# A change to a kernel

A Trainium2 kernel in Tile for eight cores. Each change is traced through the code before it is run; then its result is given, and at the end why.

## The inputs

From the reference program:

~~~python
D_MODEL = 1024
BATCH = 1
SEQ = 1024
DEPTH = 1
HEAD_DIM = 64
ROPE_THETA = 10000.0
NORM_EPS = 1e-6
NEG_INF = -1e30
BIG = 1e4
NSA_HEADS = 8
NSA_KV_HEADS = 2
NSA_GROUP = NSA_HEADS // NSA_KV_HEADS
CMP_BLOCK = 32
CMP_STRIDE = 16
CMP_HIDDEN = 256
SLC_BLOCK = 64
SLC_TOPN = 8
SLC_LOCAL = 2
WINDOW = 512
NSA_QCHUNK = 64
DSA_HEADS = 8
IDX_HEADS = 4
IDX_DIM = 64
DSA_TOPK_MAX = 256
DSA_QCHUNK = 128
D_FF = -(-8 * D_MODEL // (3 * 256)) * 256
IN_SPLIT = (
    NSA_HEADS * HEAD_DIM,
    NSA_KV_HEADS * HEAD_DIM,
    NSA_KV_HEADS * HEAD_DIM,
    NSA_KV_HEADS * HEAD_DIM,
    NSA_KV_HEADS * HEAD_DIM,
    NSA_KV_HEADS * HEAD_DIM,
    NSA_KV_HEADS * HEAD_DIM,
    3 * NSA_HEADS,
    DSA_HEADS * HEAD_DIM,
    HEAD_DIM,
    HEAD_DIM,
    IDX_HEADS * IDX_DIM,
    IDX_DIM,
    IDX_HEADS,
    2 * D_MODEL,
)
D_IN = sum(IN_SPLIT)
kernel_name = 'hybrid_nsa_dsa_gated_block'
_drawn_inputs = setup_float32
def setup_float32(seed: int = 0) -> dict:
    key = jax.random.key(0)
    ks = jax.random.split(key, 17)
    f32 = jnp.float32
    def w(k, shape, fan_in):
        return jax.random.normal(k, shape, f32) * fan_in ** -0.5
    def gain(k, shape):
        return 1.0 + 0.05 * jax.random.normal(k, shape, f32)
    return {
        'x': jax.random.normal(ks[0], (BATCH, SEQ, D_MODEL), f32),
        'norm_mix': gain(ks[1], (DEPTH, D_MODEL)),
        'w_in': w(ks[2], (DEPTH, D_MODEL, D_IN), D_MODEL),
        'cmp_pos_k': 0.1 * jax.random.normal(ks[3], (DEPTH, CMP_BLOCK, HEAD_DIM), f32),
        'cmp_w1_k': w(ks[4], (DEPTH, CMP_BLOCK * HEAD_DIM, CMP_HIDDEN), CMP_BLOCK * HEAD_DIM),
        'cmp_w2_k': w(ks[5], (DEPTH, CMP_HIDDEN, HEAD_DIM), CMP_HIDDEN),
        'cmp_pos_v': 0.1 * jax.random.normal(ks[6], (DEPTH, CMP_BLOCK, HEAD_DIM), f32),
        'cmp_w1_v': w(ks[7], (DEPTH, CMP_BLOCK * HEAD_DIM, CMP_HIDDEN), CMP_BLOCK * HEAD_DIM),
        'cmp_w2_v': w(ks[8], (DEPTH, CMP_HIDDEN, HEAD_DIM), CMP_HIDDEN),
        'w_branch_nsa': w(ks[9], (DEPTH, NSA_HEADS * HEAD_DIM, D_MODEL), NSA_HEADS * HEAD_DIM),
        'w_branch_dsa': w(ks[10], (DEPTH, DSA_HEADS * HEAD_DIM, D_MODEL), DSA_HEADS * HEAD_DIM),
        'w_out': w(ks[11], (DEPTH, D_MODEL, D_MODEL), D_MODEL),
        'norm_ffn': gain(ks[12], (DEPTH, D_MODEL)),
        'w_gate': w(ks[13], (DEPTH, D_MODEL, D_FF), D_MODEL),
        'w_up': w(ks[14], (DEPTH, D_MODEL, D_FF), D_MODEL),
        'w_down': w(ks[15], (DEPTH, D_FF, D_MODEL), D_FF),
        'norm_final': gain(ks[16], (D_MODEL,)),
    }
def setup_float32(seed=0):
    import zlib
    import numpy as np
    out = dict(_drawn_inputs(seed))
    spreads = {}
    factors = {'norm_mix': 3.323, 'cmp_pos_k': 8.0, 'cmp_pos_v': 3.856, 'norm_ffn': 3.703}
    for name, (base, spread) in spreads.items():
        noise = np.random.default_rng([zlib.crc32(name.encode()), seed]).standard_normal(out[name].shape)
        drawn = base * np.exp(spread * noise) if base else spread * noise
        out[name] = __import__('jax').numpy.asarray(drawn.astype(out[name].dtype))
    for name, factor in factors.items():
        out[name] = (out[name] * factor).astype(out[name].dtype)
    return out
def setup_inputs():
    return {k: jnp.asarray(v).astype(jnp.bfloat16) for k, v in setup_float32(0).items()}
~~~

## The kernel

This version passes the check below. Parts that the changes do not touch are left out, as marked.

~~~python
import ml_dtypes
import numpy as np
from concourse import bass, mybir
F32 = mybir.dt.float32
F16 = mybir.dt.float16
BF = mybir.dt.bfloat16
U16 = mybir.dt.uint16
I32 = mybir.dt.int32
AF = mybir.ActivationFunctionType
OP = mybir.AluOpType
AX = mybir.AxisListType
NEG = -30000.0
S = 1024
TOPK = 256
def input_shard_spec():
    return {}
def _tables():
    half = 32
    inv = (10000.0 ** (-np.arange(half, dtype=np.float32) / half)).astype(np.float32)
    ang = np.arange(S, dtype=np.float32)[:, None] * inv[None, :]
    cs = np.concatenate([np.cos(ang), np.sin(ang), -np.sin(ang)], axis=1).astype(np.float32)
    t = np.arange(S)[:, None]
    k = np.arange(S)[None, :]
    qtok = np.array([256 * j + 32 * r + i for r in range(8) for j in range(4) for i in range(32)])
    cneg = np.where(k <= t, 0.0, -4.0)[qtok].astype(np.float16)
    n = np.arange(64)[None, :]
    cm = np.where((n * 16 + 31 <= t) & (n < 63), 0.0, -1e30)[qtok].astype(np.float32)
    anyv = (np.arange(S) >= 31)[qtok].astype(np.float32)[:, None]
    j = np.arange(16)[None, :]
    cur = t // 64
    forced = (j == 0) | ((cur - j >= 0) & (cur - j < 2))
    adm = j <= cur
    keep = (adm & ~forced).astype(np.float32)
    add = np.where(~adm, -1e30, np.where(forced, 1e4, 0.0)).astype(np.float32)
    hmr = np.tile((np.arange(4)[None, :] == (np.arange(128) // 32)[:, None]).astype(np.float32), (8, 1))
    io8 = np.tile(np.arange(1, 9, dtype=np.float32)[None, :], (1024, 1))
# ... lines 37 to 62 left out
    c16 = np.concatenate([ident, e4.reshape(128, 512), par.reshape(128, 128), pick.reshape(128, 128)], axis=1)
    return cs, small.astype(np.float32), cneg, c16, kst.reshape(512, S), qst
def kernel(tc, ins, outs):
    nc = tc.nc
    pe, dve, act, pool, sp = nc.tensor, nc.vector, nc.scalar, nc.gpsimd, nc.sync
    cs_np, small_np, cneg_np, c16_np, kst_np, qst_np = _tables()
    d_cs = nc.inline_tensor(cs_np, name="tab_cs")
# ... lines 70 to 77 left out
    P_ = tc.tile_pool(name="persist", bufs=1)
    W_ = tc.tile_pool(name="wts", bufs=9)
    PS_ = tc.tile_pool(name="ps", bufs=1, space=bass.MemoryType.PSUM)
    AT = tc.tile_pool(name="att", bufs=1, side="right")
    with P_ as sb, W_ as wp, PS_ as ps:
        at = AT.__enter__()
        EP = tc.tile_pool(name="early", bufs=1)
        tp = EP.__enter__()
# ... lines 86 to 88 left out
        def wload(view, shape, wp=wp):
            t = wp.tile([128, 4096], BF, name="w", tag="w")
            n = shape[0] * shape[1]
            v = t[:, 0:n].rearrange("p (k c) -> p k c", k=shape[0])
            hk = shape[0] // 2
            for a, b in ((0, hk), (hk, shape[0])):
                d = sp.dma_start(out=v[:, a:b, :], in_=view[:, a:b, :])
                if len(wq) >= 2:
                    tc.add_manual_dep(d.ins, wq[-2].ins.name, dep, reason="pace")
                wq.append(d)
            return v
        def big(name="big"):
            return ps.tile([128, 1024], F32, name=name, tag="big", bufs=2)
        def bank(name="st"):
            return ps.tile([128, 512], F32, name=name, tag="st", bufs=3)
        def trb(shape, dt=F16, name="tr"):
            return ps.tile(shape, dt, name=name, tag="st", bufs=3)
        def bc(ap, axis, shape):
            return ap.unsqueeze(axis).to_broadcast(shape)
        xk = tp.tile([128, 1024], BF, name="xk", tag="a1")
        xq = sb.tile([128, 1024], BF, name="xq")
        sp.dma_start(out=xk[:], in_=x[bass.ds(pid * 128, 128), :])
        gmix = tp.tile([128, 1024], BF, name="gmix", tag="a2")
# ... lines 112 to 114 left out
        c16 = sb.tile([128, 896], F16, name="c16")
        sp.dma_start(out=c16[:], in_=d_c16[:, :])
        csk = tp.tile([128, 96], F32, name="csk")
        sp.dma_start(out=csk[:], in_=d_cs[bass.ds(pid * 128, 128), :])
        small = sb.tile([128, 205], F32, name="small")
        cneg = at.tile([128, 1024], F16, name="cneg")
        r2 = at.tile([128, 8, 640], F16, name="r2")
        qall = at.tile([128, 6, 512], F16, name="qall")
        qtail = at.tile([128, 2, 256], F16, name="qtail")
# ... lines 124 to 133 left out
        eps = sb.tile([128, 1], F32, name="eps")
        pool.memset(eps[:], 1e-6)
        warm0 = sb.tile([128, 1], F32, name="warm0")
        act.activation(out=warm0[:], in_=eps[:], func=AF.Sqrt)
        def wcols(a, b):
            return w_in.rearrange("(k p) c -> p k c", p=128)[:, :, a:b]
        wI = wload(wcols(1816, 2268), (8, 452))
        sp.dma_start(out=small[:], in_=d_small[bass.ds(pid * 128, 128), :])
# ... lines 142 to 149 left out
        for c in range(6):
            sp.dma_start(out=qall[64:128, c, :], in_=d_qst[:, 0:512] if c < 4 else d_qst[:, 1024:1536])
        for c in range(2):
            sp.dma_start(out=qtail[64:128, c, :], in_=d_qst[:, 512:768])
# ... lines 154 to 157 left out
        w2 = tp.tile([128, 2, 2, 64], BF, name="w2")
        post = tp.tile([128, 2, 16], BF, name="post")
        for a, n in enumerate(("k", "v")):
            pool.dma_start(out=w2[:, a, :, :], in_=ins["cmp_w2_" + n][0].rearrange("(c p) d -> p c d", p=128))
            with nc.allow_non_contiguous_dma(reason="4 KB") if hasattr(nc, "allow_non_contiguous_dma") else _null():
                pool.dma_start(out=post[:, a, :], in_=ins["cmp_pos_" + n][0].rearrange("(l two) d -> (two d) l", two=2))
        def rsqrt_(ss, tag, newton):
            y = tp.tile([128, 4], F32, name="rs_y", tag=tag + "y")
            act.activation(out=y[:, 0:1], in_=ss, func=AF.Sqrt, scale=1.0 / 1024, bias=eps[:, 0:1])
            dve.reciprocal(out=y[:, 1:2], in_=y[:, 0:1])
            if not newton:
                return y[:, 1:2]
            v = tp.tile([128, 1], F32, name="rs_v", tag=tag + "v")
            dve.tensor_scalar(out=v[:], in0=ss, scalar1=1.0 / 1024, scalar2=1e-6, op0=OP.mult, op1=OP.add)
            dve.scalar_tensor_tensor(out=y[:, 2:3], in0=y[:, 1:2], scalar=v[:, 0:1], in1=y[:, 1:2], op0=OP.mult, op1=OP.mult)
            dve.tensor_scalar(out=y[:, 2:3], in0=y[:, 2:3], scalar1=-0.5, scalar2=1.5, op0=OP.mult, op1=OP.add)
            dve.tensor_tensor(out=y[:, 3:4], in0=y[:, 2:3], in1=y[:, 1:2], op=OP.mult)
            return y[:, 3:4]
        def mm(out, terms, first=True, last=True):
            n = len(terms)
            for i, (l, r_) in enumerate(terms):
                pe.matmul(out, lhsT=l, rhs=r_, start=(first and i == 0), stop=(last and i == n - 1), skip_group_check=True)
        def rope(dst, z, cs, nh, eng=None, after=None):
            dve = eng or nc.vector
            t2 = tp.tile([128, 8, 64], F32, name="ropet", tag="xT1k" if eng else "ropet", bufs=1)
            c = bc(cs[:, 0:32], 1, [128, nh, 32])
            s_ = bc(cs[:, 32:64], 1, [128, nh, 32])
            m = bc(cs[:, 64:96], 1, [128, nh, 32])
            i0 = dve.tensor_tensor(out=dst[:, :, 0:32], in0=z[:, :, 0:32], in1=c, op=OP.mult)
            if after is not None:
                tc.add_manual_dep(i0.ins, after.ins.name, nosync, reason="order")
            dve.tensor_tensor(out=dst[:, :, 32:64], in0=z[:, :, 32:64], in1=c, op=OP.mult)
            dve.tensor_tensor(out=t2[:, 0:nh, 0:32], in0=z[:, :, 32:64], in1=m, op=OP.mult)
            dve.tensor_tensor(out=t2[:, 0:nh, 32:64], in0=z[:, :, 0:32], in1=s_, op=OP.mult)
            dve.tensor_tensor(out=dst, in0=dst, in1=t2[:, 0:nh, :], op=OP.add)
        MS = tc.manual_schedule(engines={mybir.EngineType.PE, mybir.EngineType.Activation, mybir.EngineType.DVE})
        MS.__enter__()
        sums, gained, his, los = {}, {}, {}, {}
        T = {}
        def n_sum(tag, xsrc):
            junk = tp.tile([128, 1024], BF, name="junk", tag="junk")
            sums[tag] = tp.tile([128, 1], F32, name="ss", tag=tag + "ss")
            act.activation(out=junk[:], in_=xsrc, func=AF.Square, accum_out=sums[tag][:])
        def n_gain(tag, xsrc):
            gained[tag] = tp.tile([128, 1024], F32, name="xg", tag="rl", bufs=2)
            dve.tensor_tensor(out=gained[tag][:], in0=xsrc, in1=gmix[:], op=OP.mult)
        def n_hi(tag, r):
            his[tag] = tp.tile([128, 1024], F16, name="hi", tag="xhi" + tag)
            act.activation(out=his[tag][:], in_=gained[tag][:], func=AF.Copy, scale=r)
        def n_lo(tag, r):
            los[tag] = tp.tile([128, 1024], F16, name="lo", tag="xlo" + tag)
            dve.scalar_tensor_tensor(out=los[tag][:], in0=gained[tag][:], scalar=r, in1=his[tag][:], op0=OP.mult, op1=OP.subtract)
        def n_T(src, a, tag, copy):
            pt = ps.tile([128, 8, 128], F16, name="xT", tag="st", bufs=3)
            for k in range(8):
                pe.transpose(out=pt[:, k, :], in_=src[:, 128 * k:128 * k + 128], identity=ident)
            d = tp.tile([128, 8, 128], F16, name="xT%d%s" % (a, tag), tag="xT%d%s" % (a, tag))
            copy(out=d[:], in_=pt[:])
            return d
        rk = tp.tile([128, 8, 64], F32, name="rk", tag="a3")
        sendi = tp.tile([128, 128], F16, name="sendi")
        send1 = tp.tile([128, 384], F16, name="send1")
        send2 = tp.tile([64, 5, 128], F16, name="send2")
        send3 = tp.tile([128, 5, 65], F16, name="send3")
        pool.memset(send3[:, :, 64:65], 1.0)
        ri = at.tile([128, 8, 128], F16, name="ri")
        r1 = tp.tile([128, 8, 384], F16, name="r1")
        r3 = at.tile([128, 8, 325], F16, name="r3")
        CC = tc.collective(replica_groups=[list(range(8))], shared_outs=[ri[:], r1[:], r2[0:64, :, :], r3[:]], sems=4)
# ... lines 227 to 244 left out
        ikp = tp.tile([128, 2, 64], F16, name="ikp")
# ... lines 246 to 256 left out
        zk = bank("zk")
        mm(zk[:, 0:256], [(kh[:, k, :], wK0[:, k, 0:256]) for k in range(8)], last=False)
        mm(zk[:, 0:128], [(kl[:, k, :], wK0[:, k, 0:128]) for k in range(8)], first=False)
        riq = tp.tile([128, 8, 64], F32, name="riq", tag="rq", bufs=2)
        rope(riq[:, 0:4, :], zi[:, 0:256].rearrange("p (h d) -> p h d", d=64), csq, 4)
        iq3 = tp.tile([128, 4, 4, 64], F16, name="iq3")
# ... lines 263 to 266 left out
        iw = tp.tile([128, 4], F32, name="iw")
        dve.tensor_copy(out=iw[:], in_=zg[:, 0:4])
        iqT = tp.tile([128, 4, 128], F16, name="iqT")
        iqL = tp.tile([128, 4, 128], F16, name="iqL")
# ... lines 271 to 275 left out
        kcp = tp.tile([128, 6, 64], F16, name="kcp")
# ... lines 277 to 298 left out
        k16 = tp.tile([128, 5, 64], F16, name="k16")
# ... lines 300 to 302 left out
        score = at.tile([128, 1024], F32, name="score")
        def index_mm(h):
            pi = big("pi")
            for c in range(2):
                mm(pi[:, 512 * c:512 * c + 512], [(iqT[:, h, :], ikT[:, 4 * c:4 * c + 4, :]), (iqL[:, h, :], ikT[:, 4 * c:4 * c + 4, :])])
            rl = tp.tile([128, 1024], F32, name="rl", tag="rl", bufs=2)
            act.activation(out=rl[:], in_=pi[:], func=AF.Relu)
            if h == 0:
                dve.tensor_scalar(out=score[:], in0=rl[:], scalar1=iw[:, 0:1], scalar2=None, op0=OP.mult)
            else:
                dve.scalar_tensor_tensor(out=score[:], in0=rl[:], scalar=iw[:, h:h + 1], in1=score[:], op0=OP.mult, op1=OP.add)
        index_mm(0)
# ... lines 315 to 327 left out
        cc.wait_inc(s3, 16, acquire=[r3[:]])
        CC.__exit__(None, None, None)
        kT = r2[:].rearrange("p r (c t) -> p c r t", c=5)
        V = r3[:].rearrange("p r (c d) -> p r c d", c=5)
        ROUNDS = 12
        ra = at.tile([128, 1], F32, name="ra")
        sn = at.tile([128, 1024], F32, name="sn")
        s16 = at.tile([128, 1024], F16, name="s16")
        nbs = [at.tile([128, 1], F32, name="nb", tag="nb", bufs=2)]
        pool.memset(nbs[0][:], 0.0)
        nr = iter(range(ROUNDS))
        def normalise_scores():
            dve.tensor_reduce(out=ra[:], in_=score[:], axis=AX.X, op=OP.max, apply_absolute_value=True)
            dve.tensor_scalar(out=ra[:], in0=ra[:], scalar1=1e-30, scalar2=None, op0=OP.max)
            dve.reciprocal(out=ra[:], in_=ra[:])
            dve.scalar_tensor_tensor(out=sn[:], in0=score[:], scalar=ra[:, 0:1], in1=cneg, op0=OP.mult, op1=OP.add)
            act.copy(out=s16[:], in_=sn[:])
        def rnd():
            k = next(nr)
            step = 2.0 ** -(k + 1)
            sj = at.tile([128, 1024], F16, name="sj", tag="sj")
            cnt = at.tile([128, 1], F32, name="cnt", tag="cnt", bufs=2)
            act.activation(out=sj[:], in_=s16[:], func=AF.Sign, bias=nbs[-1][:, 0:1], accum_out=cnt[:])
            d_ = at.tile([128, 1], F32, name="dl", tag="dl", bufs=2)
            pool.tensor_scalar(out=d_[:], in0=cnt[:], scalar1=float(2 * TOPK - S), scalar2=-2.0 * step, op0=OP.is_ge, op1=OP.mult)
            n_ = at.tile([128, 1], F32, name="nb", tag="nb", bufs=2)
            pool.tensor_scalar(out=n_[:], in0=d_[:], scalar1=step, scalar2=nbs[-1][:, 0:1], op0=OP.add, op1=OP.add)
            nbs.append(n_)
        zq_ = tp.tile([128, 1024], F16, name="zeq", tag="a1")
        zr = tp.tile([128, 1024], F16, name="zrank", tag="a2")
        n0 = at.tile([128, 1], F32, name="n0")
        def zeros_0():
            dve.tensor_scalar(out=zq_[:], in0=sn[:], scalar1=0.0, scalar2=None, op0=OP.is_equal)
        def zeros_a():
            dve.tensor_tensor_scan(out=zr[:], data0=zq_[:], data1=zq_[:], initial=0.0, op0=OP.add, op1=OP.max)
        def zeros_b():
            zj = tp.tile([128, 1024], F16, name="zj", tag="junk")
            dve.tensor_scalar(out=zj[:], in0=sn[:], scalar1=0.0, scalar2=0.0, op0=OP.is_gt, op1=OP.add, accum_out=n0[:])
            dve.tensor_scalar(out=n0[:], in0=n0[:], scalar1=-1.0, scalar2=float(TOPK), op0=OP.mult, op1=OP.add)
            dve.scalar_tensor_tensor(out=zq_[:], in0=zr[:], scalar=n0[:, 0:1], in1=zq_[:], op0=OP.is_gt, op1=OP.mult)
            dve.scalar_tensor_tensor(out=sn[:], in0=zq_[:], scalar=-4.0, in1=sn[:], op0=OP.mult, op1=OP.add)
        KO = [0, 256, 768, 1536, 2560]
        KD = at.tile([128, 2560], F16, name="KD")
        pool.memset(KD[64:96, :], 0.0)
        pool.memset(KD[64:65, :], 1.0)
        for j in range(4):
            pool.dma_start(out=KD[0:64, KO[j]:KO[j + 1]].rearrange("p (r t) -> p r t", t=128), in_=kT[0:64, 4, 0:2 * (j + 1), :])
        def topk():
            hi_ = at.tile([128, 1], F32, name="hi_")
            dve.tensor_scalar(out=hi_[:], in0=nbs[-1][:], scalar1=-1.0, scalar2=2.0 ** -ROUNDS, op0=OP.mult, op1=OP.add)
            zk_ = at.tile([128, 1024], F16, name="zk_")
            need = at.tile([128, 1], F32, name="need")
            dve.tensor_scalar(out=zk_[:], in0=s16[:], scalar1=hi_[:, 0:1], scalar2=0.0, op0=OP.is_gt, op1=OP.add, accum_out=need[:])
            dve.scalar_tensor_tensor(out=score[:], in0=zk_[:], scalar=-8.0, in1=sn[:], op0=OP.mult, op1=OP.add)
            t8 = at.tile([128, 8], F32, name="t8")
            dve.max(out=t8[:], in_=score[:])
            dve.tensor_scalar(out=need[:], in0=need[:], scalar1=-1.0, scalar2=float(TOPK), op0=OP.mult, op1=OP.add)
            dve.tensor_scalar(out=need[:], in0=need[:], scalar1=8.0, scalar2=None, op0=OP.min)
            o8 = at.tile([128, 8], F32, name="o8")
            th = at.tile([128, 1], F32, name="th")
            dve.scalar_tensor_tensor(out=o8[:], in0=iota8, scalar=need[:, 0:1], in1=t8[:], op0=OP.is_equal, op1=OP.mult, accum_out=th[:])
            dve.tensor_scalar(out=th[:], in0=th[:], scalar1=-2.0, scalar2=None, op0=OP.max)
            for j in range(4):
                a, b = 32 * j, 32 * j + 32
                dve.tensor_scalar(out=KD[96:128, KO[j]:KO[j + 1]], in0=sn[a:b, 0:256 * (j + 1)], scalar1=th[a:b, 0:1], scalar2=None, op0=OP.is_lt)
        zqs, q16s, rqs = {}, {}, {}
        qFh = tp.tile([64, 8, 128], F16, name="qFh")
        qFl = tp.tile([64, 8, 128], F16, name="qFl")
        qlo = tp.tile([128, 8, 64], F16, name="qlo")
        def q_mm(name, terms):
            zqs[name] = bank("zq" + name)
            mm(zqs[name][:], terms)
        def q_rope(name):
            rqs[name] = tp.tile([128, 8, 64], F32, name="rq", tag="rq", bufs=2)
            rope(rqs[name][:], zqs[name][:].rearrange("p (h d) -> p h d", d=64), csq, 8)
            q16s[name] = tp.tile([128, 8, 64], F16, name="q16", tag="q16", bufs=2)
            dve.tensor_copy(out=q16s[name][:], in_=rqs[name][:])
        def q_rope_pool(name):
            zs = tp.tile([128, 8, 64], F32, name="zs", tag="xT0k")
            act.copy(out=zs[:].rearrange("p h d -> p (h d)"), in_=zqs[name][:])
            rqs[name] = tp.tile([128, 8, 64], F32, name="rq", tag="rq", bufs=2)
            rope(rqs[name][:], zs[:], csq, 8, eng=pool)
            q16s[name] = tp.tile([128, 8, 64], F16, name="q16", tag="q16", bufs=2)
            pool.tensor_copy(out=q16s[name][:], in_=rqs[name][:])
        def q_turn(src):
            pt = trb([64, 8, 128], name="pt")
            for h in range(8):
                pe.transpose(out=pt[:, h, :], in_=src[:, h, :], identity=ident)
            return pt
        def q_out(pt, c, g):
            act.copy(out=qall[0:64, c + g, :].rearrange("p (j h i) -> p h j i", j=4, h=4),
                     in_=pt[:, 4 * g:4 * g + 4, :].rearrange("p h (j i) -> p h j i", j=4))
        th_a = tp.tile([128, 24], F32, name="th_a")
        ga = tp.tile([128, 24], F16, name="ga")
        ga32 = tp.tile([128, 24], F32, name="ga32")
        gtmp = tp.tile([128, 24, 4], F32, name="gtmp")
        gsel = at.tile([128, 4, 3, 2], F32, name="gsel")
        zgs = []
        def gate_0():
            zgs.append(trb([128, 24], F32, name="zga"))
            mm(zgs[0][:], [(qh[:, k, :], wK1[:, k, 256:280]) for k in range(8)])
        def gate_a():
            act.activation(out=th_a[:], in_=ga32[:], func=AF.Tanh, scale=0.5)
            dve.tensor_scalar(out=ga[:], in0=th_a[:], scalar1=0.5, scalar2=0.5, op0=OP.mult, op1=OP.add)
        def gate_b():
            pg = trb([128, 4, 24], F32, name="pg")
            for j in range(4):
                pe.matmul(pg[:, j, :], lhsT=E4[:, 128 * j:128 * j + 128], rhs=ga[:], start=True, stop=True, skip_group_check=True)
            dve.tensor_tensor(out=gtmp[:], in0=pg[:].rearrange("p j (a h) -> p (j a) h", h=4), in1=bc(hm, 1, [128, 24, 4]), op=OP.mult)
            dve.tensor_reduce(out=gsel[:].rearrange("p j b g -> p (j b g)"), in_=gtmp[:], axis=AX.X, op=OP.add)
        sg = sb.tile([128, 2048], F16, name="sg")
        pgms = {}
        def gm(c):
            pgms[c] = bank("pgm")
            mm(pgms[c][:], [(qh[:, k, :], wG[c][:, k, :]) for k in range(8)])
        def gm_out(c):
            act.activation(out=sg[:, 512 * c:512 * c + 512], in_=pgms[c][:], func=AF.Tanh, scale=0.5)
        phs, pbs, bias = {}, {}, {}
        gel = tp.tile([128, 4, 128], F32, name="gel", tag="a3")
        g16 = tp.tile([128, 4, 128], F16, name="g16")
        glo = tp.tile([128, 2, 128], F16, name="glo")
        def c_bias(a):
            pb = ps.tile([128, 4], F32, name="pb", tag="o", bufs=1)
            for hc in range(2):
                mm(pb[:, hc:hc + 1], [(w1[a][:, l, 128 * hc:128 * hc + 128], post[:, a, l:l + 1]) for l in range(16)])
            bias[a] = tp.tile([128, 2], F32, name="bias%d" % a)
            pbs[a] = pb
        def c_bias_out(a):
            dve.tensor_copy(out=bias[a][:], in_=pbs[a][:, 0:2])
        def c_mm(a, hc):
            if hc == 0:
                phs[a] = bank("ph")
            terms = [(l, c0) for l in range(16) for c0 in ((0, 2) if a == 0 else (4,))]
            for i, (l, c0) in enumerate(terms):
                o = phs[a][:, 256 * hc:256 * hc + 256].rearrange("p (g n) -> p g n", g=2)[:, :, (1 if l < 8 else 0):(65 if l < 8 else 64)]
                mv = r1[:].rearrange("p r (c m e) -> p c r m e", c=6, e=8)[:, c0:c0 + 2, :, :, l % 8]
                pe.matmul(o.rearrange("p g (r m) -> p g r m", r=8), lhsT=w1[a][:, l, 128 * hc:128 * hc + 128], rhs=mv,
                          start=(i == 0), stop=(i == len(terms) - 1), skip_group_check=True)
        def c_gelu(a):
            for hc in range(2):
                act.activation(out=gel[:, 2 * a + hc, 0:126].rearrange("p (g n) -> p g n", g=2),
                               in_=phs[a][:, 256 * hc:256 * hc + 256].rearrange("p (g n) -> p g n", g=2)[:, :, 1:64],
                               func=AF.Gelu_apprx_tanh, bias=bias[a][:, hc:hc + 1])
        def c_round(a):
            dve.tensor_copy(out=g16[:, 2 * a:2 * a + 2, 0:126], in_=gel[:, 2 * a:2 * a + 2, 0:126])
            if a == 0:
                dve.tensor_tensor(out=glo[:, :, 0:126], in0=gel[:, 0:2, 0:126], in1=g16[:, 0:2, 0:126], op=OP.subtract)
        kch = tp.tile([64, 2, 64], F16, name="kch")
        kcl = tp.tile([64, 2, 64], F16, name="kcl")
        pool.memset(kch[:], 0.0)
        pool.memset(kcl[:], 0.0)
        vcs = tp.tile([64, 2, 64], F16, name="vcs")
        def c_keys():
            pkc = trb([64, 512], F32, name="pkc")
            mm(pkc[:, 0:126], [(w2[:, 0, hc, :], s_[:, hc, 0:126]) for hc in range(2) for s_ in (g16, glo)])
            pk_ = pkc[:, 0:126].rearrange("p (g n) -> p g n", g=2)
            dve.tensor_copy(out=kch[:, :, 0:63], in_=pk_)
            dve.tensor_tensor(out=kcl[:, :, 0:63], in0=pk_, in1=kch[:, :, 0:63], op=OP.subtract)
        def c_values():
            pvc = trb([64, 128], F32, name="pvc")
            for g in range(2):
                mm(pvc[0:63, 64 * g:64 + 64 * g], [(g16[:, 2 + hc, 63 * g:63 * g + 63], w2[:, 1, hc, :]) for hc in range(2)])
            act.copy(out=vcs[0:63, :, :], in_=pvc[0:63, :].rearrange("p (g d) -> p g d", g=2))
        sc = tp.tile([128, 8, 64], F32, name="sc", tag="xT0k")
        mxc = tp.tile([128, 8], F32, name="mxc")
        ec = tp.tile([128, 8, 64], F32, name="ec", tag="xT1k")
        zc = tp.tile([128, 8], F32, name="zc")
        pc16 = tp.tile([128, 8, 64], F16, name="pc16")
        pcs = tp.tile([128, 2, 64], F32, name="pcs")
        bs = tp.tile([128, 2, 16], F32, name="bs")
        selb = tp.tile([128, 2, 16], F32, name="selb")
        m8 = tp.tile([128, 2, 8], F32, name="m8")
        sadd = tp.tile([128, 2, 64], F16, name="sadd")
        pool.memset(sadd[:], 0.0)
        acc = at.tile([128, 2, 4, 64], F32, name="acc")
        pT = tp.tile([64, 2, 512], F16, name="pT", tag="xhik")
        pos = []
        def cmp_scores():
            psc = bank("psc")
            for h in range(8):
                g = h // 4
                mm(psc[:, 64 * h:64 * h + 64], [(qFh[:, h, :], kch[:, g, :]), (qFl[:, h, :], kch[:, g, :]), (qFh[:, h, :], kcl[:, g, :])])
            dve.tensor_tensor(out=sc[:], in0=psc[:].rearrange("p (h n) -> p h n", h=8), in1=bc(cmask, 1, [128, 8, 64]), op=OP.add)
            dve.tensor_reduce(out=mxc[:], in_=sc[:], axis=AX.X, op=OP.max)
            dve.tensor_tensor(out=sc[:], in0=sc[:], in1=bc(mxc[:], 2, [128, 8, 64]), op=OP.subtract)
        def cmp_exp():
            act.activation(out=ec[:], in_=sc[:], func=AF.Exp, scale=0.125)
        def cmp_probs():
            dve.tensor_reduce(out=zc[:], in_=ec[:], axis=AX.X, op=OP.add)
            dve.reciprocal(out=zc[:], in_=zc[:])
            dve.tensor_scalar(out=zc[:], in0=zc[:], scalar1=anyv, scalar2=None, op0=OP.mult)
            dve.tensor_tensor(out=ec[:], in0=ec[:], in1=bc(zc[:], 2, [128, 8, 64]), op=OP.mult)
            for g in range(2):
                dve.tensor_reduce(out=pcs[:, g, :], in_=ec[:, 4 * g:4 * g + 4, :].rearrange("p h n -> p n h"), axis=AX.X, op=OP.add)
            dve.tensor_reduce(out=bs[:], in_=pcs[:].rearrange("p g (j f) -> p g j f", f=4), axis=AX.X, op=OP.add)
            dve.tensor_tensor(out=bs[:, :, 1:16], in0=bs[:, :, 1:16], in1=pcs[:, :, 3:60:4], op=OP.add)
            dve.tensor_tensor(out=bs[:], in0=bs[:], in1=bc(keep, 1, [128, 2, 16]), op=OP.mult)
            dve.tensor_tensor(out=bs[:], in0=bs[:], in1=bc(addc, 1, [128, 2, 16]), op=OP.add)
            for g in range(2):
                dve.max(out=m8[:, g, :], in_=bs[:, g, :])
                dve.match_replace(out=selb[:, g, :], in_to_replace=m8[:, g, :], in_values=bs[:, g, :], imm_value=-3e38)
            dve.tensor_scalar(out=sadd[:, :, 1:17], in0=selb[:], scalar1=-2e38, scalar2=NEG, op0=OP.is_ge, op1=OP.mult)
        def slc_rows():
            pse = big("pse")
            for g in range(2):
                pe.matmul(pse[64:128, 512 * g:512 * g + 512], lhsT=sadd[:, g, :], rhs=E4, start=True, stop=True, skip_group_check=True)
            act.copy(out=qall[64:96, 2:4, :].rearrange("p g c -> p (g c)"), in_=pse[64:96, :])
        def cmp_turn():
            act.copy(out=pc16[:], in_=ec[:])
            ppt = trb([64, 8, 128], name="ppt")
            for h in range(8):
                pe.transpose(out=ppt[:, h, :], in_=pc16[:, h, :], identity=ident)
            for g in range(2):
                act.copy(out=pT[:, g, :].rearrange("p (j h i) -> p h j i", j=4, h=4),
                         in_=ppt[:, 4 * g:4 * g + 4, :].rearrange("p h (j i) -> p h j i", j=4))
        def cmp_out():
            po = bank("po")
            for g in range(2):
                for j in range(4):
                    pe.matmul(po[:, 64 * (4 * g + j):64 * (4 * g + j) + 64], lhsT=pT[0:63, g, 128 * j:128 * j + 128], rhs=vcs[0:63, g, :], start=True, stop=True, skip_group_check=True)
            for g in range(2):
                dve.tensor_tensor(out=acc[:, g, :, :], in0=po[:, 256 * g:256 * g + 256].rearrange("p (j d) -> p j d", j=4),
                                  in1=bc(gsel[:, :, 0, g], 2, [128, 4, 64]), op=OP.mult)
        zst = [at.tile([128, 4, 65], F16, name="zst%d" % a) for a in range(6)]
        for a in range(6):
            pool.memset(zst[a][:], 0.0)
        nblk = [0]
        def keys(kind, kc, j, k0, k1, K):
            if kind == "dsa":
                return KD[0:K, KO[j] + k0:KO[j] + k1]
            return kT[0:K, kc, k0 // 128:k1 // 128, :]
        def pieces(kind, qi, j, k0, k1):
            c = slice(128 * j, 128 * j + 128)
            if kind == "dsa":
                return [(k0, k1, qall[:, qi, c], 128)]
            res = []
            lo = 256 * (j - 2) + 256 if kind == "win" else 0
            if kind == "win" and j >= 2 and k0 < lo:
                res.append((k0, min(k1, lo), qtail[:, qi, 128 * (j - 2):128 * (j - 2) + 128], 128))
            a, b = max(k0, lo, 0), min(k1, 256 * j)
            if a < b:
                res.append((a, b, qall[0:96, qi, c], 96))
            a, b = max(k0, 256 * j), k1
            if a < b:
                res.append((a, b, qall[:, qi, c], 128))
            return res
        def s_phase(B):
            kind, qi, kc, _ = B
            st = zst[nblk[0]]
            nblk[0] += 1
            for j in range(4):
                lo_k = max(0, 256 * (j - 2)) if kind == "win" else 0
                n = 256 * (j + 1) - lo_k
                t, off = (bank if j < 2 else big)("s%d" % j), 0
                for a in range(0, n, 512):
                    for k0, k1, q, K in pieces(kind, qi, j, lo_k + a, lo_k + min(n, a + 512)):
                        pe.matmul(t[:, off + k0 - lo_k:off + k1 - lo_k], lhsT=q, rhs=keys(kind, kc, j, k0, k1, K),
                                  start=True, stop=True, skip_group_check=True)
                dve.tensor_reduce(out=st[:, j, 64:65], in_=t[:, off:off + n], axis=AX.X, op=OP.max, negate=True)
            return st
        def r_phase(B, st):
            kind, qi, kc, _ = B
            pr = trb([65, 512], F32, name="pr")
            for j in range(4):
                pe.matmul(pr[:, 128 * j:128 * j + 128], lhsT=st[:, j, :], rhs=ident, start=True, stop=True, skip_group_check=True)
            act.copy(out=qall[64:65, qi, :], in_=pr[64:65, :])
            if kind == "win":
                act.copy(out=qtail[64:65, qi, :], in_=pr[64:65, 256:512])
        def t_phase(B):
            kind, qi, kc, fin = B
            o_ = ps.tile([128, 4, 65], F32, name="o", tag="o", bufs=1)
            def pv(p, j1, pt):
                for e in range(2):
                    for j in range(p, j1):
                        pe.matmul(o_[:, j, :], lhsT=pt[:, e, 128 * (j - p):128 * (j - p) + 128], rhs=V[:, 2 * p + e, kc, :],
                                  start=(p == 0 and e == 0 and j == 0), stop=(p == 3 and e == 1), skip_group_check=True)
            late = None
            for p in range(4):
                j1 = min(4, p + 3) if kind == "win" else 4
                w = 128 * (j1 - p)
                s_ = (big if p < 2 else bank)("sT")[:].rearrange("p (e c) -> p e c", e=2)
                for e in range(2):
                    kt = 2 * p + e
                    run = []
                    for j in range(p, j1):
                        for k0, k1, q, K in pieces(kind, qi, j, 128 * kt, 128 * kt + 128):
                            run.append((j, q, K))
                    i = 0
                    while i < len(run):
                        j, q, K = run[i]
                        m = i + 1
                        if K == 96:
                            while m < len(run) and run[m][2] == 96:
                                m += 1
                            q = qall[0:96, qi, 128 * j:128 * (j + m - i)]
                        pe.matmul(s_[:, e, 128 * (j - p):128 * (j - p + m - i)], lhsT=keys(kind, kc, j, 128 * kt, 128 * kt + 128, K),
                                  rhs=q, start=True, stop=True, skip_group_check=True)
                        i = m
                pt = at.tile([128, 2, 512], F16, name="pt", tag="pt", bufs=3)
                act.activation(out=pt[:, :, 0:w], in_=s_[:, :, 0:w], func=AF.Exp, scale=0.125)
                if late:
                    pv(*late)
                late = (p, j1, pt)
                yield
            pv(*late)
            rz = at.tile([128, 4], F32, name="rz", tag="rz", bufs=2)
            dve.reciprocal(out=rz[:], in_=o_[:, :, 64])
            fin(o_, rz)
        def fin_nsa(branch, g, last):
            def f(o_, rz):
                dve.tensor_tensor(out=rz[:], in0=rz[:], in1=gsel[:, :, branch, g], op=OP.mult)
                t = at.tile([128, 4, 64], F32, name="ft", tag="ft", bufs=1)
                dve.tensor_tensor(out=t[:], in0=o_[:, :, 0:64], in1=bc(rz[:], 2, [128, 4, 64]), op=OP.mult)
                if last:
                    dve.tensor_tensor(out=oa[:, g, :, :], in0=acc[:, g, :, :], in1=t[:], op=OP.add)
                else:
                    dve.tensor_tensor(out=acc[:, g, :, :], in0=acc[:, g, :, :], in1=t[:], op=OP.add)
            return f
        def fin_dsa(g):
            def f(o_, rz):
                dve.tensor_tensor(out=ob[:, g, :, :], in0=o_[:, :, 0:64], in1=bc(rz[:], 2, [128, 4, 64]), op=OP.mult)
            return f
        def to_T(o, name):
            po_ = bank("poT")
            for g in range(2):
                for j in range(4):
                    for a in range(2):
                        pe.matmul(po_[64 * a:64 * a + 64, :].rearrange("p (c t) -> p c t", c=4)[:, 2 * g:2 * g + 2, 32 * j:32 * j + 32],
                                  lhsT=o[:, g, j, :], rhs=pick[:, a, :], start=True, stop=True, skip_group_check=True)
            d = tp.tile([128, 4, 128], F16, name=name)
            act.copy(out=d[:].rearrange("p c t -> p (c t)"), in_=po_[:])
            return d
        def branch(oT, w, dst, gate):
            py = big("py")
            for c in range(2):
                mm(py[:, 512 * c:512 * c + 512], [(oT[:, k, :], w[:, k, 512 * c:512 * c + 512]) for k in range(4)])
            dve.scalar_tensor_tensor(out=dst, in0=gate, scalar=1.0, in1=py[:], op0=OP.add, op1=OP.mult)
        BW = [("win", g, 2 + g, fin_nsa(2, g, False)) for g in range(2)]
        BS = [("slc", 2 + g, g, fin_nsa(1, g, True)) for g in range(2)]
        BD = [("dsa", 4 + g, 4, fin_dsa(g)) for g in range(2)]
# ... lines 668 to 670 left out
        c_bias(0)
        rnd()
        q_rope("a")
        dve.tensor_copy(out=ga32[:], in_=zgs[0][:])
# ... lines 675 to 678 left out
        c_mm(0, 1)
        rnd()
        pt = q_turn(q16s["a"])
        dve.tensor_copy(out=qFh[:], in_=pt[:])
        for g in range(2):
            dve.tensor_copy(out=qall[0:64, g, :].rearrange("p (j h i) -> p h j i", j=4, h=4),
                            in_=qFh[:, 4 * g:4 * g + 4, :].rearrange("p h (j i) -> p h j i", j=4))
        dve.tensor_copy(out=qtail[0:64, :, :], in_=qall[0:64, 0:2, 256:512])
        pt = q_turn(qlo)
        dve.tensor_copy(out=qFl[:], in_=pt[:])
        c_gelu(0)
        gate_a()
        c_bias(1)
        c_bias_out(1)
        rnd()
        c_round(0)
        st0 = s_phase(BW[0])
        c_keys()
        c_mm(1, 0)
        c_mm(1, 1)
        dve.tensor_copy(out=qall[0:64, 2:4, :], in_=qall[0:64, 0:2, :])
        rnd()
        r_phase(BW[0], st0)
        rnd()
        cmp_scores()
        c_gelu(1)
        gate_b()
        gm(0)
        rnd()
        gm_out(0)
        cmp_exp()
        c_round(1)
        c_values()
        rnd()
        zeros_a()
        t0 = t_phase(BW[0])
        next(t0)
        cmp_probs()
        rnd()
        next(t0)
        gm(1)
        rnd()
        gm_out(1)
        next(t0)
        cmp_turn()
        rnd()
        next(t0)
        slc_rows()
        st1 = s_phase(BW[1])
        rnd()
        cmp_out()
        next(t0, None)
        st2 = s_phase(BS[0])
        rnd()
        r_phase(BW[1], st1)
        t1 = t_phase(BW[1])
        next(t1)
        next(t1)
        q_mm("b", [(qh[:, k, :], wQb[:, k, :]) for k in range(8)])
        q_rope_pool("b")
        next(t1)
        next(t1)
        zeros_b()
        r_phase(BS[0], st2)
        gm(2)
        next(t1, None)
        gm_out(2)
        gm(3)
        gm_out(3)
        pt = q_turn(q16s["b"])
        q_out(pt, 4, 0)
        q_out(pt, 4, 1)
        EP.__exit__(None, None, None)
        W2_ = tc.tile_pool(name="wts2", bufs=6, reuse_waits="tile")
        w2p = W2_.__enter__()
        LP = tc.tile_pool(name="late", bufs=1, reuse_waits="tile")
        tp = LP.__enter__()
        oa = tp.tile([128, 2, 4, 64], F16, name="oa")
        ob = tp.tile([128, 2, 4, 64], F16, name="ob")
        m1 = tp.tile([128, 1024], F16, name="m1")
        wg_v = ins["w_gate"][0].rearrange("(k p) c -> p k c", p=128)
        wu_v = ins["w_up"][0].rearrange("(k p) c -> p k c", p=128)
        wd_v = ins["w_down"][0].rearrange("(k p) c -> p k c", p=128)
        gffn = tp.tile([128, 1024], BF, name="gffn")
        pool.dma_start(out=gffn[:], in_=ins["norm_ffn"][0:1, :].to_broadcast([128, 1024]))
        gfin = tp.tile([128, 1024], BF, name="gfin")
        pool.dma_start(out=gfin[:], in_=ins["norm_final"][:].unsqueeze(0).to_broadcast([128, 1024]))
        ffw = []
        for c in range(6):
            n = 512 if c < 5 else 256
            ffw += [(v[:, :, 512 * c:512 * c + n], (8, n)) for v in (wg_v, wu_v)]
        for a in range(6):
            nk = 4 if a < 5 else 2
            ffw.append((wd_v[:, 4 * a:4 * a + nk, :], (nk, 1024)))
        ffw = [wload(v, sh, wp=w2p if 5 <= i < 11 else wp) for i, (v, sh) in enumerate(ffw)]
        t2 = t_phase(BS[0])
        next(t2)
        topk()
        next(t2)
        st3 = s_phase(BS[1])
        next(t2)
        next(t2)
        next(t2, None)
        r_phase(BS[1], st3)
        st4 = s_phase(BD[0])
        for _ in t_phase(BS[1]):
            pass
        r_phase(BD[0], st4)
        st5 = s_phase(BD[1])
        oaT = to_T(oa, "oaT")
        for _ in t_phase(BD[0]):
            pass
        r_phase(BD[1], st5)
        branch(oaT, wbr[0], m1[:], sg[:, 0:1024])
        for _ in t_phase(BD[1]):
            pass
        MS.__exit__(None, None, None)
        AT.__exit__(None, None, None)
        L2 = tc.tile_pool(name="late2", bufs=1, side="right", reuse_waits="tile")
        l2 = L2.__enter__()
        obT = to_T(ob, "obT")
        m2 = tp.tile([128, 1024], F16, name="m2")
        mgT = tp.tile([128, 8, 128], F16, name="mgT")
        hres = l2.tile([128, 1024], F32, name="hres")
        hg = tp.tile([128, 1024], BF, name="hg")
        hT = tp.tile([128, 8, 128], BF, name="hT")
        identb = sb.tile([128, 128], BF, name="identb")
        pool.tensor_copy(out=identb[:], in_=ident)
        junk2 = l2.tile([128, 1024], BF, name="junk2")
        ss2 = l2.tile([128, 2], F32, name="ss2")
        ssh = l2.tile([128, 1], F32, name="ssh")
        def turned(src, dst, c, idn, dt):
            pt = trb([128, 4, 128], dt=dt, name="ptT")
            for k in range(4):
                pe.transpose(out=pt[:, k, :], in_=src[:, 512 * c + 128 * k:512 * c + 128 * k + 128], identity=idn)
            dve.tensor_copy(out=dst[:, 4 * c:4 * c + 2, :], in_=pt[:, 0:2, :])
            act.copy(out=dst[:, 4 * c + 2:4 * c + 4, :], in_=pt[:, 2:4, :])
# ... lines 816 to 823 left out
        for a, c in ((0, 0), (0, 1), (1, 0), (1, 1)):
            mm(ph2[c][:], [(mgT[:, k, :], wo[a][:, k % 4, 512 * c:512 * c + 512]) for k in range(4 * a, 4 * a + 4)], first=a == 0, last=a == 1)
        for c in range(2):
            cs_ = slice(512 * c, 512 * c + 512)
# ... lines 828 to 834 left out
        ffa = tp.tile([128, 2816], F16, name="ffa")
        aT = tp.tile([128, 22, 128], F16, name="aT")
        for c in range(6):
            n = 512 if c < 5 else 256
            wg, wu = ffw[2 * c], ffw[2 * c + 1]
            pf = big("pf")
            mm(pf[:, 0:n], [(hT[:, k, :], wg[:, k, :]) for k in range(8)])
            mm(pf[:, 512:512 + n], [(hT[:, k, :], wu[:, k, :]) for k in range(8)])
            sl = tp.tile([128, 512], F32, name="sl", tag="sl", bufs=2)
# ... lines 844 to 849 left out
        warm = tp.tile([128, 1], F32, name="warm")
# ... lines 851 to 858 left out
        ssf = tp.tile([128, 1], F32, name="ssf")
# ... lines 860 to 862 left out
        for c in range(2):
            every = tp.tile([128, 8, 512], BF, name="every%d" % c)
            snd = tp.tile([128, 512], BF, name="snd%d" % c)
# ... lines 866 to 870 left out
            for j in range(4):
                (sp if j % 2 else act).dma_start(out=ov[j][:, :, 512 * c:512 * c + 512], in_=every[32 * j:32 * j + 32, :, :])
        L2.__exit__(None, None, None)
        LP.__exit__(None, None, None)
        W2_.__exit__(None, None, None)
class _null:
    def __enter__(self):
        return self
    def __exit__(self, *a):
        return False
~~~

## The check

Each version is built for the chip and then run in the instruction-level simulator with its race detector on. The run must end, and the outputs must be finite and agree with the reference within bounds. A version can fail by a data race, a semaphore race, a deadlock, NaN or inf, wrong values, a read of memory that it has not written, or a refusal by the build. The simulator fills memory that was never written with NaN and refuses most reads of bytes that still belong to an earlier tile. Tile gives a tile its slot at its first write; tiles of one tag take their slots in the order in which the code first writes them, while other ready work may be reordered; a deadlock over slots is found when the kernel is built.

## Change 1, to the kernel above

~~~diff
--- before.py
+++ after.py
@@ -360,10 +360,11 @@
             dve.tensor_scalar(out=zq_[:], in0=sn[:], scalar1=0.0, scalar2=None, op0=OP.is_equal)
         def zeros_a():
             dve.tensor_tensor_scan(out=zr[:], data0=zq_[:], data1=zq_[:], initial=0.0, op0=OP.add, op1=OP.max)
-        def zeros_b():
+        def zeros_n():
             zj = tp.tile([128, 1024], F16, name="zj", tag="junk")
             dve.tensor_scalar(out=zj[:], in0=sn[:], scalar1=0.0, scalar2=0.0, op0=OP.is_gt, op1=OP.add, accum_out=n0[:])
             dve.tensor_scalar(out=n0[:], in0=n0[:], scalar1=-1.0, scalar2=float(TOPK), op0=OP.mult, op1=OP.add)
+        def zeros_b():
             dve.scalar_tensor_tensor(out=zq_[:], in0=zr[:], scalar=n0[:, 0:1], in1=zq_[:], op0=OP.is_gt, op1=OP.mult)
             dve.scalar_tensor_tensor(out=sn[:], in0=zq_[:], scalar=-4.0, in1=sn[:], op0=OP.mult, op1=OP.add)
         KO = [0, 256, 768, 1536, 2560]
@@ -546,8 +547,10 @@
                 for j in range(4):
                     pe.matmul(po[:, 64 * (4 * g + j):64 * (4 * g + j) + 64], lhsT=pT[0:63, g, 128 * j:128 * j + 128], rhs=vcs[0:63, g, :], start=True, stop=True, skip_group_check=True)
             for g in range(2):
-                dve.tensor_tensor(out=acc[:, g, :, :], in0=po[:, 256 * g:256 * g + 256].rearrange("p (j d) -> p j d", j=4),
+                t = at.tile([128, 4, 64], F32, name="ct", tag="ft", bufs=2)
+                dve.tensor_tensor(out=t[:], in0=po[:, 256 * g:256 * g + 256].rearrange("p (j d) -> p j d", j=4),
                                   in1=bc(gsel[:, :, 0, g], 2, [128, 4, 64]), op=OP.mult)
+                pool.tensor_tensor(out=acc[:, g, :, :], in0=acc[:, g, :, :], in1=t[:], op=OP.add)
         zst = [at.tile([128, 4, 65], F16, name="zst%d" % a) for a in range(6)]
         for a in range(6):
             pool.memset(zst[a][:], 0.0)
@@ -636,12 +639,12 @@
         def fin_nsa(branch, g, last):
             def f(o_, rz):
                 dve.tensor_tensor(out=rz[:], in0=rz[:], in1=gsel[:, :, branch, g], op=OP.mult)
-                t = at.tile([128, 4, 64], F32, name="ft", tag="ft", bufs=1)
+                if not last:
+                    dve.tensor_tensor(out=acc[:, g, :, :], in0=o_[:, :, 0:64], in1=bc(rz[:], 2, [128, 4, 64]), op=OP.mult)
+                    return
+                t = at.tile([128, 4, 64], F32, name="ft", tag="ft", bufs=2)
                 dve.tensor_tensor(out=t[:], in0=o_[:, :, 0:64], in1=bc(rz[:], 2, [128, 4, 64]), op=OP.mult)
-                if last:
-                    dve.tensor_tensor(out=oa[:, g, :, :], in0=acc[:, g, :, :], in1=t[:], op=OP.add)
-                else:
-                    dve.tensor_tensor(out=acc[:, g, :, :], in0=acc[:, g, :, :], in1=t[:], op=OP.add)
+                pool.tensor_tensor(out=oa[:, g, :, :], in0=acc[:, g, :, :], in1=t[:], op=OP.add)
             return f
         def fin_dsa(g):
             def f(o_, rz):
@@ -698,56 +701,57 @@
         c_mm(1, 1)
         dve.tensor_copy(out=qall[0:64, 2:4, :], in_=qall[0:64, 0:2, :])
         rnd()
+        rnd()
         r_phase(BW[0], st0)
-        rnd()
         cmp_scores()
+        rnd()
         c_gelu(1)
         gate_b()
+        c_round(1)
+        st1 = s_phase(BW[1])
+        rnd()
         gm(0)
-        rnd()
+        cmp_exp()
         gm_out(0)
-        cmp_exp()
-        c_round(1)
         c_values()
-        rnd()
-        zeros_a()
         t0 = t_phase(BW[0])
         next(t0)
+        rnd()
+        r_phase(BW[1], st1)
+        gm(1)
         cmp_probs()
-        rnd()
         next(t0)
-        gm(1)
         rnd()
         gm_out(1)
         next(t0)
+        rnd()
         cmp_turn()
-        rnd()
         next(t0)
         slc_rows()
-        st1 = s_phase(BW[1])
-        rnd()
-        cmp_out()
         next(t0, None)
+        zeros_a()
+        rnd()
         st2 = s_phase(BS[0])
-        rnd()
-        r_phase(BW[1], st1)
         t1 = t_phase(BW[1])
         next(t1)
+        rnd()
         next(t1)
         q_mm("b", [(qh[:, k, :], wQb[:, k, :]) for k in range(8)])
         q_rope_pool("b")
         next(t1)
         next(t1)
-        zeros_b()
         r_phase(BS[0], st2)
+        next(t1, None)
+        cmp_out()
         gm(2)
-        next(t1, None)
         gm_out(2)
-        gm(3)
-        gm_out(3)
         pt = q_turn(q16s["b"])
         q_out(pt, 4, 0)
         q_out(pt, 4, 1)
+        gm(3)
+        gm_out(3)
+        zeros_n()
+        zeros_b()
         EP.__exit__(None, None, None)
         W2_ = tc.tile_pool(name="wts2", bufs=6, reuse_waits="tile")
         w2p = W2_.__enter__()
@@ -773,18 +777,22 @@
         ffw = [wload(v, sh, wp=w2p if 5 <= i < 11 else wp) for i, (v, sh) in enumerate(ffw)]
         t2 = t_phase(BS[0])
         next(t2)
-        topk()
-        next(t2)
         st3 = s_phase(BS[1])
         next(t2)
         next(t2)
+        next(t2)
         next(t2, None)
+        topk()
         r_phase(BS[1], st3)
+        t3 = t_phase(BS[1])
+        next(t3)
+        next(t3)
+        next(t3)
+        next(t3)
+        next(t3, None)
         st4 = s_phase(BD[0])
-        for _ in t_phase(BS[1]):
-            pass
+        st5 = s_phase(BD[1])
         r_phase(BD[0], st4)
-        st5 = s_phase(BD[1])
         oaT = to_T(oa, "oaT")
         for _ in t_phase(BD[0]):
             pass
~~~

### Trace

1. Hunks, in order.
 - `zeros_b` is split: `zeros_n` holds `zj` (tag "junk") and the two `n0` writes; `zeros_b` keeps the updates of `zq_` and `sn`.
 - `cmp_out` now writes `ct` (tag "ft", bufs=2) on DVE, then adds it to `acc` on Pool.
 - `fin_nsa`: the window branch stores into `acc`; the selected branch writes `ft` (bufs=2), then Pool writes `oa`.
 - Main sequence, first part: `rnd`, `st1`, `r_phase(BW[1])`, `gm`, `zeros_a`, `cmp_out` and the zeros calls move. Tags "st", "big", "o" and the qall rows are touched.
 - Main sequence, second part: `topk` moves after t2, `t3` is stepped by hand, and `st4`, `st5` are adjacent.

2. Is `acc` written before it is read? The old first writer was `cmp_out`. New order: `next(t0, None)` runs `fin_nsa(2, 0, False)` and stores `acc[:, 0]`; `next(t1, None)` runs g=1 and stores `acc[:, 1]`; the next line is `cmp_out()`, which reads and rewrites both halves on Pool. BS[0] finishes at `next(t2, None)` and reads `acc[:, 0]`; BS[1] finishes at t3's last next and reads `acc[:, 1]`. The sum is window + compressed + selected, the same three terms in another fp32 order. Cross-engine DVE to Pool edges on `acc` come from Tile's tracking, and `manual_schedule` names only PE, Activation and DVE. Closed by the position of `next(t1, None)`.

3. Are the operands of the Pool adds legal? `acc`, `t` and `oa` are SBUF tiles of 128 partitions. The PSUM operands `po` and `o_` stay in DVE instructions, one PSUM tensor each. The Trainium skill's GPSIMD page forbids PSUM to Pool, and none of these adds has it. Pool also follows Pool on `acc` (cmp_out, then the final add); each core touches its own 16 partitions in both, so no other core's output is read.

4. Tag "ft", two slots. First writes in DVE order: ct g0, ct g1, ft BS0, ft BS1. The third needs ct g0 released by its Pool add, which depends only on `acc[:, 0]` and ct g0. The fourth needs ct g1 likewise. Neither Pool add waits on a later DVE instruction. The name `oa` is bound before t2 begins, and `to_T(oa, ...)` comes after t3 ends. No cycle.

5. Round count against ROUNDS = 12. New calls: after `c_bias(0)` 1, after `c_mm(0, 1)` 2, after `c_bias_out(1)` 3, the adjacent pair 4 and 5, after `cmp_scores` 6, after st1 7, after the first `next(t0)` 8, after the second 9, after the third 10, after `zeros_a` 11, after the first `next(t1)` 12. The old sequence also prints 12, so `next(nr)` never runs out. In the adjacent pair, the second Sign reads `nbs[-1]`, produced by Pool from the first `cnt`. With two slots of nb, dl and cnt, round k overwrites values from round k-2, whose readers are earlier. `topk` still reads the twelfth nb.

6. Generator steps. t0: four nexts, then `next(t0, None)`. t1: four, then a fifth with None. t2: one before st3, three after, then None. t3: four and None. Each reaches `fin` once.

7. The zeros chain: `zeros_a` fills `zr`, later `zeros_n` fills `n0` from an unchanged `sn`, then `zeros_b` reads `zr`, `n0` and `zq_` and updates `sn`. All of that precedes `EP.__exit__`, so `tp` still names the early pool when `zj` is made. Rounds read `s16`, not `sn`. `topk` is later and sees the updated `sn`. `zeros_0`'s call is in a part left out; `zeros_a` has only moved later, so that order is kept.

8. Does the earlier `st1` see its rows? `qall[0:64, g]` for g=0,1 and `qtail[0:64]` were filled after `q_turn(q16s["a"])`, and the upper rows come by DMA. Row 64 of block 1 must hold its initial value during `s_phase(BW[1])`; its only overwriter is `r_phase(BW[1], st1)`, placed after. t0 uses block 0 meanwhile, and t1 starts after that r_phase. For st2, `slc_rows` still writes `qall[64:96, 2:4]` first, after `cmp_probs` makes `sadd`. st3 reads block 3 before `r_phase(BS[1])`. st4 and st5 read `KD[96:128]`, now written by the `topk()` call before them; each uses its own `zst` entry.

9. PSUM tags, program order on PE, ACT and DVE. The question is whether a tile with a later reader can hold the last slot.
 - "st" (3 slots): `ph` for a=1 lives across pr and psc and is read by `c_gelu(1)` before pg. psc is read inside `cmp_scores`. s0 and s1 of st1 are reduced inside s_phase. pgm0 lives over `rnd` or ACT work only, with no allocation until `gm_out(0)`. pgm1 lives across the second `next(t0)`, where p=1 takes "big"; `gm_out(1)` precedes the p=2 bank. gm(2) and gm(3) are read at once, and the q_turn tile by the two `q_out` calls before gm(3).
 - "big" (2): every sT is read by Exp before its yield, pse by a copy, s2 and s3 by reduces.
 - "o" (1): pb is read by `c_bias_out` long before; t0, t1, t2 and t3 end before the next begins. st3 inside t2 takes no "o".
At most one tile of a tag stays open at a new allocation of that tag in this stretch, so no slot cycle appears.

10. Shared SBUF tags in the early pool. `sc` and `ec` occupy xT0k and xT1k; `cmp_turn` is the last reader of `ec` and stays before `q_rope_pool("b")`, which writes `zs` and the rope scratch there. `pT` (xhik) lives until the later `cmp_out`, still before `EP.__exit__`; no printed tile takes xhik in between. `vcs` and `gsel` have been written by `c_values` and `gate_b`. `c_values` follows `c_round(1)`, which follows `c_gelu(1)`.

11. Weights: the uses remain gm(0), gm(1), q_mm b, gm(2), gm(3), so the tag "w" releases come in the former order, and the ffw loads stay after them. A refusal for weight slots has no new cause.

12. Space: "ft" grows by one slot of 4·64·4 = 1024 bytes in the right-hand pool. Several tiles lie in lines left out, so the total cannot be formed. The printed part is large, so a refusal is possible, but nothing shows it.

13. Names: `ct` and `t` are local in `cmp_out`, `t3` is new, and `zeros_n` is defined and called. `rz` is multiplied by `gsel` before either branch of `f`, so early return loses nothing.

14. Weighing: no fault is met on the printed lines. The riskiest new access is Pool's read of `acc` in `cmp_out`, because the former initial write has gone; `next(t1, None)`, which stores the second half just before it, closes it. The remaining doubt is the extra 1 KiB. The forecast is that the version passes.

Verdict before the run: it passes the check (chance of passing: 85 in 100).

### Result

The version passed the check.

## Why change 1 passed

A near version read memory that it had not written, or went out of bounds:

~~~text
concourse.bass_interp.WorkerFailure: Worker process crashed during simulation: 1 (exit code 1), 2 (exit code 1), 3 (exit code 1), 4 (exit code 1), 5 (exit code 1), 6 (exit code 1), 7 (exit code 1), 8 (exit code 1)
Worker 1 raised RuntimeError: Attempt to read data for sbuf tensor acc_566 (id: 113) accessed memory that's uninitialized
(The other workers' errors are in this exception's `raised`, and on stderr.)
~~~

From that version to this one:

~~~diff
--- before.py
+++ after.py
@@ -702,4 +702,5 @@
         dve.tensor_copy(out=qall[0:64, 2:4, :], in_=qall[0:64, 0:2, :])
         rnd()
+        rnd()
         r_phase(BW[0], st0)
         cmp_scores()
@@ -732,5 +733,4 @@
         rnd()
         st2 = s_phase(BS[0])
-        cmp_out()
         t1 = t_phase(BW[1])
         next(t1)
@@ -743,4 +743,5 @@
         r_phase(BS[0], st2)
         next(t1, None)
+        cmp_out()
         gm(2)
         gm_out(2)
~~~

The weakest place was `cmp_out`, which changed from writing `acc` to adding into it: `in0=acc[:, g, :, :]`. `acc` has no memset, so each half needs its window store first: `acc[:, 0]` from `next(t0, None)`, `acc[:, 1]` from `next(t1, None)`. This version calls `cmp_out()` directly after `next(t1, None)`, so both stores precede it in program order, and Tile orders the DVE store before the Pool read.

The near version called `cmp_out()` between `st2 = s_phase(BS[0])` and `t1 = t_phase(BW[1])`. Half 0 was already stored, but half 1 was not, since t1 had not started. Its run stopped at a read of `acc_566` that was "uninitialized". The message names the tensor only; by the code it is half 1, the half with no earlier writer. Tile orders the accesses it is given and cannot supply an earlier writer. The rule comes from the code and the message.

Before the change `cmp_out` wrote `acc` itself, ahead of `next(t0, None)`, and that protected it. The near version also had only 11 `rnd()` calls for `ROUNDS = 12`; what that alone does was not run.

On a chip. No chip run of this version is shown, and a pass in the simulator leaves that open.

The trace in hindsight. Step 2 decided it, by placing both window stores before `cmp_out()`. Its phrase "in another fp32 order" is loose: only the two operands of one commutative add are swapped, and the grouping (compressed + window) + selected is kept. Step 9's "pgm0 lives over `rnd` or ACT work" is false for `rnd`: it stands before `gm(0)`, and only `cmp_exp()` lies between `gm(0)` and `gm_out(0)`. Step 13 calls `ct` a local; it is only the tile's `name="ct"`, and the local is `t`. The recounts of 12 rounds, the generator steps and 1024 bytes hold. The pass settles step 12's open space doubt and step 7's left-out `zeros_0` call.

To carry over. When a change turns a buffer's first writer into an accumulate, list the new first writer of every slice and check that each one precedes the accumulate in program order.
